# A change to a kernel

A Trainium2 kernel in raw Bass. Each change is traced through the code before it is run; then its result is given, and at the end why.

## The inputs

From the reference program:

~~~python
D_MODEL = 1024
BATCH = 1
SEQ = 1024
DEPTH = 2
D_PLE = 256
N_MIXERS = 2
GDN_HEADS = 8
GDN_DK = 128
GDN_DV = 128
GDN_CONV = 4
GDN_CHUNK = 64
GDN_QK = GDN_HEADS * GDN_DK
GDN_V = GDN_HEADS * GDN_DV
GDN_IN = 2 * GDN_QK + 2 * GDN_V + 2 * GDN_HEADS
FOX_HEADS = 16
FOX_DH = 64
FOX_BLOCK = 128
FOX_W = FOX_HEADS * FOX_DH
FOX_IN = 4 * FOX_W + FOX_HEADS
N_GDN = (DEPTH + 1) // 2
N_FOX = DEPTH // 2
DN_ALPHA = (2 * DEPTH) ** 0.25
DN_BETA = (8 * DEPTH) ** -0.25
LN_EPS = 1e-5
RMS_EPS = 1e-6
kernel_name = 'hybrid_gdn_fox_deepnorm_ple'
F32 = jnp.float32
_drawn_inputs = setup_inputs
def setup_inputs(seed: int = 0) -> dict:
    key = jax.random.key(seed)
    ks = jax.random.split(key, 20)
    nrm = jax.random.normal
    x = nrm(ks[0], (BATCH, SEQ, D_MODEL), F32)
    p = nrm(ks[1], (DEPTH, BATCH, SEQ, D_PLE), F32)
    ln_g = 1.0 + 0.02 * nrm(ks[2], (DEPTH, D_MODEL), F32)
    ln_b = 0.02 * nrm(ks[3], (DEPTH, D_MODEL), F32)
    ple_w_gate = nrm(ks[4], (DEPTH, D_MODEL, D_MODEL), F32) * D_MODEL ** -0.5
    ple_w_proj = nrm(ks[5], (DEPTH, D_PLE, D_MODEL), F32) * D_PLE ** -0.5
    gdn_w_in = nrm(ks[6], (N_GDN, D_MODEL, GDN_IN), F32) * D_MODEL ** -0.5
    gdn_conv_w = nrm(ks[7], (N_GDN, GDN_CONV, 2 * GDN_QK + GDN_V), F32) * GDN_CONV ** -0.5
    gdn_a_log = jnp.log(jax.random.uniform(ks[8], (N_GDN, GDN_HEADS), F32, 1.0, 16.0))
    dt = jnp.exp(jax.random.uniform(ks[9], (N_GDN, GDN_HEADS), F32, np.log(1e-3), np.log(1e-1)))
    gdn_dt_bias = dt + jnp.log(-jnp.expm1(-dt))
    gdn_norm_g = 1.0 + 0.02 * nrm(ks[10], (N_GDN, GDN_DV), F32)
    gdn_w_out = nrm(ks[11], (N_GDN, GDN_V, D_MODEL), F32) * (GDN_V ** -0.5) * DN_BETA
    fox_w_in = nrm(ks[12], (N_FOX, D_MODEL, FOX_IN), F32) * D_MODEL ** -0.5
    fox_b_f = jax.random.uniform(ks[13], (N_FOX, FOX_HEADS), F32, 1.0, 5.0)
    fox_q_norm_g = 1.0 + 0.02 * nrm(ks[14], (N_FOX, FOX_DH), F32)
    fox_k_norm_g = 1.0 + 0.02 * nrm(ks[15], (N_FOX, FOX_DH), F32)
    fox_w_out = nrm(ks[16], (N_FOX, FOX_W, D_MODEL), F32) * (FOX_W ** -0.5) * DN_BETA
    return {'x': x, 'p': p, 'ln_g': ln_g, 'ln_b': ln_b, 'ple_w_gate': ple_w_gate,
            'ple_w_proj': ple_w_proj, 'gdn_w_in': gdn_w_in, 'gdn_conv_w': gdn_conv_w,
            'gdn_a_log': gdn_a_log, 'gdn_dt_bias': gdn_dt_bias, 'gdn_norm_g': gdn_norm_g,
            'gdn_w_out': gdn_w_out, 'fox_w_in': fox_w_in, 'fox_b_f': fox_b_f,
            'fox_q_norm_g': fox_q_norm_g, 'fox_k_norm_g': fox_k_norm_g, 'fox_w_out': fox_w_out}
def setup_inputs(seed=0):
    import zlib
    import numpy as np
    out = dict(_drawn_inputs(seed))
    spreads = {}
    factors = {'gdn_norm_g': 8.0, 'fox_q_norm_g': 8.0, 'fox_k_norm_g': 8.0}
    for name, (base, spread) in spreads.items():
        noise = np.random.default_rng([zlib.crc32(name.encode()), seed]).standard_normal(out[name].shape)
        drawn = base * np.exp(spread * noise) if base else spread * noise
        out[name] = __import__('jax').numpy.asarray(drawn.astype(out[name].dtype))
    for name, factor in factors.items():
        out[name] = (out[name] * factor).astype(out[name].dtype)
    return out
~~~

## The kernel

This version passes the check below. Parts that the changes do not touch are left out, as marked.

~~~python
import numpy as np
from contextlib import ExitStack
import concourse.bass as bass
from concourse import mybir
F32 = mybir.dt.float32
F32R = mybir.dt.float32r
ALU = mybir.AluOpType
ACT = mybir.ActivationFunctionType
P = 128
D = 1024
T = 1024
KT = D // P
NT = T // P
HALF = 512
H = 8
DK = 128
TAPS = 4
BIG = 1e30
RMS_EPS = 1e-6
# ... lines 20 to 27 left out
    def sb(self, name, shape, dtype=F32):
        return self.enter_context(self.nc.sbuf_tensor(f"{self.name}_{name}", shape, dtype))
    def ps(self, name, shape):
        return self.enter_context(self.nc.psum_tensor(f"{self.name}_{name}", shape, F32))
    def sem(self, name):
        self.semaphores.append(self.nc.alloc_semaphore(f"{self.name}_{name}"))
        return self.semaphores[-1]
# ... lines 35 to 48 left out
    def __call__(self, instruction, signal=None, ends=True):
        if not ends:
            return
        sem = self.own if signal is None else signal
# ... lines 53 to 57 left out
        step(pool.affine_select(out=ap, in_=ap, compare_op=compare, fill=fill, base=base,
                                pattern=pattern, channel_multiplier=multiplier))
    step(pool.memset(c["ident"][:], 0.0))
    step(pool.affine_select(out=c["ident"][:], in_=c["ident"][:], compare_op=ALU.not_equal, fill=1.0, base=0,
                            pattern=[[-1, P]], channel_multiplier=1), ident_made)
# ... lines 63 to 71 left out
    step(pool.affine_select(out=view, in_=view, compare_op=ALU.not_equal, fill=-1.0, base=-1,
                            pattern=[[-2, P // 2]], channel_multiplier=1))
# ... lines 74 to 84 left out
def transpose_input(nc, x, c, xh, xl, after):
    with Phase(nc, "in") as ph:
        sb, ps, sem = ph.sb, ph.ps, ph.sem
# ... lines 88 to 125 left out
        def _(act):
            step = Step(act, act_step)
            for n in range(2 * NT):
                where, src = piece(n)
                act.wait_ge(x_turned, n + 1)
                step(act.activation(xh[where], src, ACT.Copy), high_made)
        @block.vector
        def _(dve):
            step = Step(dve, dve_step)
            for n in range(2 * NT):
                where, src = piece(n)
                dve.wait_ge(high_made, n + 1)
                step(dve.tensor_tensor(xl[where], src, xh[where].bitcast(F32), ALU.subtract), low_made)
def log_one_plus(dve, step, y, out, z2, series):
    step(dve.tensor_scalar(z2[:], y[:], 2.0, None, ALU.add))
    step(dve.reciprocal(out[:], z2[:]))
    step(dve.tensor_tensor(y[:], y[:], out[:], ALU.mult))
    step(dve.tensor_tensor(z2[:], y[:], y[:], ALU.mult))
    step(dve.tensor_scalar(series[:], z2[:], 2.0 / 17, None, ALU.mult))
    for odd in (15, 13, 11, 9, 7, 5, 3):
        step(dve.scalar_tensor_tensor(series[:], series[:], 2.0 / odd, z2[:], ALU.add, ALU.mult))
    step(dve.scalar_tensor_tensor(out[:], series[:], 2.0, y[:], ALU.add, ALU.mult))
# ... lines 148 to 153 left out
AT_FIRST = 8
AT_VALUES = 9
AT_LEVELS = 11
# ... lines 157 to 172 stand in the diff
AT_G_SUMS = 24
AT_G_ROWS = 28
def delta_net(nc, c, ring, ahead, after, xh, xl, gates, w_in, gate_bias, a_log_dram, conv_w, norm_g, g_rows_dram, qkvz_space, o_t):
    with Phase(nc, "gdn") as ph:
        sb, ps, sem = ph.sb, ph.ps, ph.sem
        w_raw = column_blocks(ring)
        w_hi = sb("w_hi", [P, 2, KT, P], F32R)
        w_lo = sb("w_lo", [P, 2, KT, P], F32R)
        raw = sb("raw", [P, 2, TAPS - 1 + T])
        qkvz = qkvz_space[:].rearrange("p (b n) t -> p b n t", b=2)
        g_rows = sb("g_bc", [P, T])
        lower = sb("lower", [P, T])
        inv = sb("inv", [P, T])
        inv_t = sb("inv_t", [P, T])
        att_t = sb("att_t", [P, T])
        y = sb("y", [P, 2, T // 4])
        k_rows = sb("k_rows", [P, T])
        v_rows = sb("v_rows", [P, T])
        eg = sb("eg", [P, T])
        squares = sb("squares", [P, T])
        rest = sb("rest", [P, P])
        v_new = sb("v_new", [P, P])
# ... lines 195 to 201 stand in the diff
        ab_hi, ab_lo = sb("ab_hi", [P, KT, 2 * H], F32R)[:], sb("ab_lo", [P, KT, 2 * H], F32R)[:]
        work = [by_head(o_t[:, 2, n * NT * H:(n + 1) * NT * H]) for n in range(6)]
        dt_bias, a_log = o_t[:, 3, 0:H], o_t[:, 3, H:2 * H]
        own_rows = o_t[0:NT * H, 4, 0:P]
        unit = [ps(f"unit{n}", [P, HALF]) for n in range(2)]
        w0, w1, w2 = ps("w0", [P, T]), ps("w1", [P, T]), ps("w2", [P, T])
        w_loaded = [sem(f"w_loaded{n}") for n in range(2)]
        g_loaded = sem("g_loaded")
        small = sem("taps_loaded")
        pool_step, act_step, dve_step = sem("gdn_pool_step"), sem("gdn_act_step"), sem("gdn_dve_step")
        w_high, w_low = sem("w_high"), sem("w_low")
# ... lines 213 to 218 stand in the diff
        k_turned, kd_made = sem("k_turned"), sem("kd_made")
        kk_made, qk_made, att_made = sem("kk_made"), sem("qk_made"), sem("att_made")
        q_decayed, inv2_made, inv2_turned, inv2_copied = sem("q_decayed"), sem("inv2_made"), sem("inv2_turned"), sem("inv2_copied")
# ... lines 222 to 225 left out
        gate_loaded, gate_high, gate_low = sem("gate_loaded"), sem("gate_high"), sem("gate_low")
        ab_product, ab_copied, ab_turned = sem("ab_product"), sem("ab_copied"), sem("ab_turned")
        exp_beta, exp_alpha, abs_made, g_made = sem("exp_beta"), sem("exp_alpha"), sem("abs_made"), sem("g_made")
# ... lines 229 to 234 stand in the diff
        def chunk(n):
            return slice(n * P, (n + 1) * P)
        @block.sync
        def _(sp):
# ... lines 239 to 243 left out
            sp.dma_start(ab_raw, w_in[:, 4 * H * DK:4 * H * DK + 2 * H].rearrange("(k p) n -> p k n", p=P)
# ... lines 245 to 271 left out
        def _(pool):
            step = Step(pool, pool_step)
            def low_part(j):
                pool.wait_ge(w_high, j + 1)
                step(pool.tensor_tensor(w_lo[:, j % 2], w_raw[:, j % 2], w_hi[:, j % 2].bitcast(F32),
                                        ALU.subtract), w_low)
            low_part(0)
            for it in range(H + 1):
                p = it - 1
# ... lines 281 to 291 stand in the diff
                        q = qkvz[:, p % 2, 0]
                        step(pool.tensor_tensor(q, q, eg[:], ALU.mult), q_decayed)
        @block.tensor
        def _(pe):
            def project(it, s):
                u, k = s // KT, s % KT
                n, j, half = 8 * it + u, 4 * it + u // 2, u % 2
                if k == 0:
                    pe.wait_ge(w_low, j + 1)
                    if n >= 2:
                        pe.wait_ge(unit_taken, n - 1)
                out, ts = unit[n % 2][:], slice(half * HALF, (half + 1) * HALF)
                pe.matmul(out, w_hi[:, j % 2, k, :], xh[:, k, ts], start=(k == 0), stop=False)
                pe.matmul(out, w_hi[:, j % 2, k, :], xl[:, k, ts], start=False, stop=False)
                mm = pe.matmul(out, w_lo[:, j % 2, k, :], xh[:, k, ts], start=False, stop=(k == KT - 1))
                if k == KT - 1:
                    mm.then_inc(unit_made, 1)
            def gate_work(s):
                if s == AT_GATES:
                    pe.wait_ge(gate_low, 1)
                    for half in range(2):
                        out, ts = w2[0:2 * H, half * HALF:(half + 1) * HALF], slice(half * HALF, (half + 1) * HALF)
                        for k in range(KT):
                            pe.matmul(out, ab_hi[:, k], xh[:, k, ts], start=(k == 0), stop=False)
                            pe.matmul(out, ab_hi[:, k], xl[:, k, ts], start=False, stop=False)
                            mm = pe.matmul(out, ab_lo[:, k], xh[:, k, ts], start=False, stop=(k == KT - 1))
                    mm.then_inc(ab_product, 1)
                if s == AT_GATES_TURNED:
                    pe.wait_ge(ab_copied, 1)
                    for n in range(NT):
                        mm = pe.transpose(w0[:, n * 2 * H:(n + 1) * 2 * H], ab_rows[:, chunk(n)],
                                          c["ident"][0:2 * H, 0:2 * H])
                    mm.then_inc(ab_turned, 1)
                if s == AT_G_SUMS:
                    pe.wait_ge(g_made, 1)
                    g = work[5].rearrange("p c h -> p (c h)")
                    pe.matmul(w1[:, 0:NT * H], c["tri"][:], g, start=True, stop=True)
                    pe.matmul(w1[:, HALF:HALF + NT * H], c["ones"][:], g, start=True, stop=True).then_inc(g_summed, 1)
# ... lines 330 to 333 left out
            def keep_warm(s):
                if s < AT_FIRST:
                    return
                if s == AT_FIRST:
                    pe.wait_ge(unit_taken, 8 * H)
                pe.matmul(unit[s % 2][:], w_hi[:, 0, 0, :], xh[:, 0, 0:HALF], start=True, stop=True)
            def column_sums(outs, src, signal):
                for half, out in enumerate(outs):
# ... lines 342 to 345 left out
                for n in chunks:
                    mm = pe.transpose(out[:, chunk(n)], src[:, chunk(n)], c["ident"][:])
                mm.then_inc(signal, 1)
# ... lines 349 to 355 stand in the diff
                        mm = pe.matmul(w2[:, chunk(n)], k[:, chunk(n)], k[:, chunk(n)], start=True, stop=True)
                    mm.then_inc(kk_made, 1)
                if s == AT_QK:
                    for n in range(NT):
                        mm = pe.matmul(w1[:, chunk(n)], k[:, chunk(n)], q[:, chunk(n)], start=True, stop=True)
# ... lines 361 to 365 left out
                if s == AT_KEYS:
                    if p:
                        pe.wait_ge(o_rms, p)
                    turn(w0, k, k_turned, range(NT))
                if s == AT_VALUES:
                    pe.wait_ge(v_ready, p + 1)
                    pe.wait_ge(att_made, p + 1)
# ... lines 373 to 380 stand in the diff
                    for g in range(2):
                        if what == 0:
                            if level == 0:
# ... lines 384 to 391 left out
                        if what == 1:
# ... lines 393 to 397 left out
                            for n in range(4):
                                mm = pe.matmul(w1[:, g * HALF + 64 * n:g * HALF + 64 * n + 64],
# ... lines 400 to 402 left out
                        if what == 2 and level < LEVELS - 1:
# ... lines 404 to 406 left out
                            turn(w0, inv_t, t_turned, range(4 * g, 4 * g + 4))
                n, what = (s - AT_CHUNKS) // 3, (s - AT_CHUNKS) % 3
                if 0 <= n < NT and s >= AT_CHUNKS:
                    if what == 0:
# ... lines 411 to 413 left out
                        pe.matmul(w0[:, chunk(n)], state[:, n % 2], q[:, chunk(n)], start=True, stop=False)
# ... lines 415 to 419 left out
                    if what == 2:
                        pe.wait_ge(vn_made, NT * p + n + 1)
                        pe.matmul(w1[:, 0:P], k_rows[:, chunk(n)], v_new[:], start=True, stop=True).then_inc(ds_made, 1)
                        pe.matmul(w0[:, chunk(n)], v_new[:], att_t[:, chunk(n)], start=False, stop=True
                                  ).then_inc(o_made, 1)
            for it in range(H + 1):
                for s in range(STEPS):
                    if it == 0:
                        gate_work(s)
                    if it < H:
                        project(it, s)
                    else:
# ... lines 432 to 443 stand in the diff
        def _(act):
            step = Step(act, act_step)
            def high_part(j):
# ... lines 447 to 452 left out
                step(act.activation(w_hi[:, j % 2], w_raw[:, j % 2], ACT.Copy), w_high)
            def take_unit(it, u):
                n, block_n, half = 8 * it + u, 3 * it + u // 2, u % 2
                act.wait_ge(unit_made, n + 1)
                if u >= 6:
                    if it >= 2:
                        act.wait_ge(o_done, it - 1)
                    step(act.activation(qkvz[:, it % 2, 3, half * HALF:(half + 1) * HALF], unit[n % 2][:], ACT.Copy),
                         unit_taken)
# ... lines 462 to 464 left out
                at = TAPS - 1 + half * HALF
                step(act.activation(raw[:, block_n % 2, at:at + HALF], unit[n % 2][:], ACT.Copy), unit_taken)
            def gate_work(s):
# ... lines 468 to 470 left out
                if s == AT_GATES_TURNED:
                    nc.scalar.preload_act_table_set("natural_log_exp_and_others")
                    act.wait_ge(ab_turned, 1)
                    turned = w0[:, 0:2 * NT * H].rearrange("p (c h) -> p c h", h=2 * H)
                    step(act.activation(work[0], turned[:, :, 0:H], ACT.Exp, scale=-1.0), exp_beta)
# ... lines 476 to 478 left out
                if s == AT_G_SUMS:
# ... lines 480 to 482 left out
                    step(act.activation(gates["last"][:], by_head(w1[:, HALF:HALF + NT * H]), ACT.Exp), g_exps)
# ... lines 484 to 486 left out
            def root(out, sums, signal, scale, bias):
                nc.scalar.preload_act_table_set("natural_log_exp_and_others")
                for half, part in enumerate(sums):
                    step(act.activation(out[:, half * HALF:(half + 1) * HALF], part, ACT.Ln, bias=bias,
                                        scale=scale))
                step(act.activation(out[:], out[:], ACT.Exp, scale=-0.5), signal)
            def own_work(h, s):
                q, k = qkvz[:, h % 2, 0], qkvz[:, h % 2, 1]
                if s == AT_SILU:
                    act.wait_ge(conv_made, 6 * h + 4)
# ... lines 497 to 511 stand in the diff
                    act.wait_ge(exponents, 2 * h + 2)
                    step(act.activation(att_t[:], att_t[:], ACT.Exp), decays)
                if s == AT_EG:
                    if h:
                        act.wait_ge(o_done, h)
                    step(act.activation(eg[:], g_rows[:], ACT.Exp), eg_made)
# ... lines 518 to 521 left out
            for it in range(H + 1):
                p = it - 1
                for s in range(STEPS):
# ... lines 525 to 529 left out
                        gate_work(s)
                    if it < H:
                        own_work(it, s)
                    if p < 0:
# ... lines 534 to 540 stand in the diff
                            step(act.activation(k_rows[:, chunk(n)], w0[:, chunk(n)], ACT.Copy,
                                                scale=gates["k_decay"][:, n, p:p + 1]),
                                 kd_made, n == NT - 1)
# ... lines 544 to 548 left out
                    if s == AT_VALUES:
                        act.wait_ge(v_turned, p + 1)
                        for n in range(NT):
                            step(act.activation(v_rows[:, chunk(n)], w1[:, chunk(n)], ACT.Copy,
                                                scale=gates["beta"][:, n, p:p + 1]),
                                 bv_made, n == NT - 1)
                    level, what = (s - AT_LEVELS) // 3, (s - AT_LEVELS) % 3
                    if 0 <= level < LEVELS - 1 and what == 2:
                        for g in range(2):
                            act.wait_ge(t_turned, 10 * p + 2 * level + g + 1)
                            step(act.activation(inv[:, g * HALF:(g + 1) * HALF], w0[:, g * HALF:(g + 1) * HALF],
                                                ACT.Copy), t_copied)
                    if s == AT_O_TAKE:
                        act.wait_ge(o_made, NT * p + NT // 2)
                        step(act.activation(o_t[:, p, 0:HALF], w0[:, 0:HALF], ACT.Copy), o_taken)
                    if s == AT_O_SQUARES:
                        act.wait_ge(o_made, NT * p + NT)
                        step(act.activation(o_t[:, p, HALF:T], w0[:, HALF:T], ACT.Copy), o_taken)
                        step(act.activation(eg[:], o_t[:, p], ACT.Square), o_squared)
                if it < H:
                    take_unit(it, 7)
                    v, z = qkvz[:, it % 2, 2], qkvz[:, it % 2, 3]
                    act.wait_ge(conv_made, 6 * it + 6)
                    step(act.activation(v, v, ACT.Silu), v_ready)
                    step(act.activation(z, z, ACT.Silu), z_ready)
        @block.vector
        def _(dve):
# ... lines 576 to 582 stand in the diff
            def gate_work(s):
                if s == AT_GATES_TURNED:
                    dve.wait_ge(exp_beta, 1)
                    step(dve.tensor_scalar(work[0], work[0], 1.0, None, ALU.add))
                    step(dve.reciprocal(gates["beta"][:], work[0]))
                    turned = w0[:, 0:2 * NT * H].rearrange("p (c h) -> p c h", h=2 * H)
                    step(dve.tensor_tensor(work[3], turned[:, :, H:2 * H],
                                           dt_bias.unsqueeze(1).to_broadcast([P, NT, H]), ALU.add))
                    step(dve.scalar_tensor_tensor(work[1], work[3], -1.0, work[3], ALU.mult, ALU.min), abs_made)
                    dve.wait_ge(exp_alpha, 1)
                    log_one_plus(dve, step, work[2], work[1], work[4], work[0])
                    step(dve.scalar_tensor_tensor(work[0], work[3], 0.0, work[1], ALU.max, ALU.add))
                    step(dve.scalar_tensor_tensor(work[5], work[0], -1.0,
                                                  a_log.unsqueeze(1).to_broadcast([P, NT, H]),
                                                  ALU.mult, ALU.mult), g_made)
                if s == AT_G_SUMS:
                    dve.wait_ge(g_summed, 1)
                    step(dve.tensor_copy(gates["g"][:], by_head(w1[:, 0:NT * H])), g_copied)
                    step(dve.tensor_tensor(work[0], by_head(w1[:, HALF:HALF + NT * H]), gates["g"][:], ALU.subtract),
                         g_copied)
                    dve.wait_ge(g_exps, 1)
                    step(dve.scalar_tensor_tensor(gates["neg_beta_eg"][:], gates["neg_beta_eg"][:], -1.0,
                                                  gates["beta"][:], ALU.mult, ALU.mult))
            def convolve(it, u, part):
                kind, half = u // 2, u % 2
                if part == 0:
                    dve.wait_ge(unit_taken, 8 * it + u + 1)
                src = raw[:, (3 * it + kind) % 2]
                out = qkvz[:, it % 2, kind, half * HALF:(half + 1) * HALF]
# ... lines 612 to 614 left out
                if part == 0:
                    step(dve.tensor_scalar(out, shifted, weight, None, ALU.mult))
                else:
                    step(dve.scalar_tensor_tensor(out, shifted, weight, out, ALU.mult, ALU.add),
# ... lines 619 to 632 left out
            def head_work(p, s):
                if s == AT_KK:
                    dve.wait_ge(kk_made, p + 1)
                    dve.wait_ge(decays, 2 * p + 1)
                    for g in range(2):
                        for n in range(4 * g, 4 * g + 4):
                            step(dve.scalar_tensor_tensor(lower[:, chunk(n)], w2[:, chunk(n)],
                                                          gates["beta"][:, n, p:p + 1], lower[:, chunk(n)],
                                                          ALU.mult, ALU.mult), None, n % 4 == 3)
                        four = slice(g * HALF, (g + 1) * HALF)
                        view = lambda ap: ap[:, four].rearrange("p (n t) -> p n t", n=4)
                        step(dve.tensor_tensor(view(inv), view(lower), c["odd_below"][:].unsqueeze(1).to_broadcast(
                            [P, 4, P]), ALU.mult))
                        step(dve.tensor_tensor(view(inv), view(inv), c["ident"][:].unsqueeze(1).to_broadcast(
                            [P, 4, P]), ALU.add), inv2_made)
                if s == AT_VALUES:
                    step(dve.memset(state[:, 0], 0.0), s_made)
                if s == AT_O_NORM:
                    dve.wait_ge(o_rms, p + 1)
                    dve.wait_ge(z_ready, p + 1)
                    step(dve.scalar_tensor_tensor(o_t[:, p], o_t[:, p], gain[:, 0:1], eg[:], ALU.mult, ALU.mult))
                    step(dve.tensor_tensor(o_t[:, p], o_t[:, p], qkvz[:, p % 2, 3], ALU.mult), o_done)
                if s == AT_QK:
                    dve.wait_ge(qk_made, p + 1)
                    dve.wait_ge(decays, 2 * p + 2)
                    step(dve.tensor_tensor(att_t[:, 0:HALF], w1[:, 0:HALF], att_t[:, 0:HALF], ALU.mult))
                    step(dve.tensor_tensor(att_t[:, HALF:T], w1[:, HALF:T], att_t[:, HALF:T], ALU.mult), att_made)
                level, what = (s - AT_LEVELS) // 3, (s - AT_LEVELS) % 3
                if 0 <= level < LEVELS:
                    for g in range(2):
                        four = slice(g * HALF, g * HALF + 256)
                        if what == 0:
                            dve.wait_ge(y_product, 12 * p + 2 * level + g + 1)
                            mask = c["level_mask"][:, level].unsqueeze(1).to_broadcast([P, 4, P // 2])
                            step(dve.tensor_tensor(y[:, g].rearrange("p (n t) -> p n t", n=4),
                                                   w2[:, four].rearrange("p (n t) -> p n t", n=4), mask, ALU.mult),
                                 y_made)
                        if what == 1:
                            dve.wait_ge(x_product, 12 * p + 2 * level + g + 1)
                            x = right_halves(inv_t[:, g * HALF:(g + 1) * HALF], level)
                            step(dve.tensor_tensor(x, x, as_blocks(w1[:, four], level), ALU.add), x_made)
                n, what = (s - AT_CHUNKS) // 3, (s - AT_CHUNKS) % 3
                if 0 <= n < NT and s >= AT_CHUNKS:
                    if what == 0:
                        dve.wait_ge(ks_made, NT * p + n + 1)
                        step(dve.scalar_tensor_tensor(rest[:], w2[:, 0:P], gates["neg_beta_eg"][:, n, p:p + 1],
                                                      v_rows[:, chunk(n)], ALU.mult, ALU.add), rest_made)
# ... lines 680 to 682 left out
                    if what == 2:
                        dve.wait_ge(ds_made, NT * p + n + 1)
                        step(dve.scalar_tensor_tensor(state[:, (n + 1) % 2], state[:, n % 2],
                                                      gates["last"][:, n, p:p + 1], w1[:, 0:P], ALU.mult, ALU.add),
# ... lines 687 to 698 left out
def mixer_out(nc, c, ring, ahead, after, o, turned, residual, w_out, ln_g, ln_b, w_hi, w_lo, x1, name):
    with Phase(nc, name) as ph:
        sb, ps, sem = ph.sb, ph.ps, ph.sem
# ... lines 702 to 708 left out
        rstd, eps = sb("rstd", [P, 2]), sb("eps", [P, 1])
# ... lines 710 to 861 left out
def gated_embedding(nc, c, ring, ahead, after, x1, p_emb, w_gate, w_proj, out_dram, xh, xl, stored, name):
    KP = p_emb.shape[1] // P
    with Phase(nc, name) as ph:
        sb, ps, sem = ph.sb, ph.ps, ph.sem
        RAW, KW = 2, KP + KT
        w_raw = ring
        w_hi, w_lo = sb("w_hi", [P, KW, D], F32R), sb("w_lo", [P, KW, D], F32R)
# ... lines 869 to 1049 left out
        def _(dve):
# ... lines 1051 to 1062 left out
            def add(t, half):
# ... lines 1064 to 1099 left out
FH = 16
DH = 64
PAIRS = FH // 2
# ... lines 1103 to 1105 left out
def fox_values(nc, c, ring, ahead, after, xh, xl, w_in, b_f, c_rows, values, gate_z):
    with Phase(nc, "fv") as ph:
        sb, ps, sem = ph.sb, ph.ps, ph.sem
        RAW, PANELS = 4, 4
        w_raw = value_blocks(ring)
        w_hi, w_lo = sb("w_hi", [P, 2, KT, HALF], F32R), sb("w_lo", [P, 2, KT, HALF], F32R)
# ... lines 1112 to 1146 left out
        def _(pe):
            def multiply(n, t, k):
# ... lines 1149 to 1151 left out
                pe.matmul(bank[t][:], xh[:, k, ts], w_hi[:, b, k], start=(k == 0), stop=False)
                pe.matmul(bank[t][:], xh[:, k, ts], w_lo[:, b, k], start=False, stop=False)
                mm = pe.matmul(bank[t][:], xl[:, k, ts], w_hi[:, b, k], start=False, stop=(k == KT - 1))
# ... lines 1155 to 1161 left out
            for n in range(1, PANELS):
                pe.wait_ge(w_low, (n + 1) * KT)
                for t in range(NT):
                    if n == 1 and t == 1:
                        pe.wait_ge(taken, NT)
                        pe.wait_ge(f_low, 1)
                        for k in range(KT):
                            for half in range(2):
                                out, ts = bank[NT - 2 + half][0:FH], slice(half * HALF, (half + 1) * HALF)
                                pe.matmul(out, f_hi[:, k], xh[:, k, ts], start=(k == 0), stop=False)
                                pe.matmul(out, f_hi[:, k], xl[:, k, ts], start=False, stop=False)
                                mm = pe.matmul(out, f_lo[:, k], xh[:, k, ts], start=False, stop=(k == KT - 1))
# ... lines 1174 to 1200 left out
        def _(act):
            step = Step(act, act_step)
            def high(m):
# ... lines 1204 to 1210 left out
                step(act.activation(w_hi[:, n % 2, k], w_raw[:, m % RAW], ACT.Copy), w_high)
# ... lines 1212 to 1238 left out
        def _(dve):
            step = Step(dve, dve_step)
            def low(m):
                n, k = m // KT, m % KT
                dve.wait_ge(w_high, m + 1)
                step(dve.tensor_tensor(w_lo[:, n % 2, k], w_raw[:, m % RAW], w_hi[:, n % 2, k].bitcast(F32),
# ... lines 1245 to 1251 left out
            step(dve.tensor_tensor(work[0][:], small_bank, bias[:].unsqueeze(1).to_broadcast([P, NT, FH]), ALU.add))
            step(dve.scalar_tensor_tensor(work[1][:], work[0][:], -1.0, work[0][:], ALU.mult, ALU.min), abs_made)
# ... lines 1254 to 1258 left out
            dve.wait_ge(c_summed, 1)
            step(dve.tensor_scalar(work[4][:], small_bank, -1.0, None, ALU.mult), c_ready)
            for m in range(3 * KT, PANELS * KT):
# ... lines 1262 to 1268 stand in the diff
def fox_attention(nc, c, ring, ahead, after, xh, xl, w_in, q_gain, k_gain, c_rows, values, gate_z):
    with Phase(nc, "fa") as ph:
        sb, ps, sem = ph.sb, ph.ps, ph.sem
        w_raw = column_blocks(ring)
        w_hi, w_lo = sb("w_hi", [P, 2, KT, P], F32R), sb("w_lo", [P, 2, KT, P], F32R)
        qk = sb("qk", [P, 2, 2, T])
        root = sb("root", [P, 2, T])
        decay = sb("decay", [P, 2, T])
        probs = sb("probs", [P, 3, T])
        probs_t = sb("probs_t", [P, 2, T])
# ... lines 1279 to 1282 left out
        eps = sb("eps", [P, 1])
        unit = [ps(f"unit{n}", [P, HALF]) for n in range(2)]
        scores, turned = ps("scores", [P, T]), ps("turned", [P, T])
# ... lines 1286 to 1291 left out
        w_high, w_low, unit_made, unit_taken = sem("w_high"), sem("w_low"), sem("unit_made"), sem("unit_taken")
        squared, summed, normed = sem("squared"), sem("summed"), sem("normed")
# ... lines 1294 to 1316 left out
        def _(sp):
# ... lines 1318 to 1321 left out
            for n, g in enumerate((q_gain, k_gain)):
# ... lines 1323 to 1325 left out
            for it in range(PAIRS + 1):
                if it >= 1:
                    for head in range(2):
# ... lines 1329 to 1334 left out
                        if it < PAIRS and 2 * it + head + 2 < 2 * PAIRS:
# ... lines 1336 to 1339 left out
            sp.wait_ge(w_low, 2 * PAIRS)
            after.start(sp)
        @block.gpsimd
        def _(pool):
            step = Step(pool, pool_step)
            step(pool.memset(eps[:], RMS_EPS))
# ... lines 1346 to 1352 left out
            for j in range(2 * PAIRS):
                pool.wait_ge(w_high, j + 1)
                step(pool.tensor_tensor(w_lo[:, j % 2], w_raw[:, j % 2], w_hi[:, j % 2].bitcast(F32),
                                        ALU.subtract), w_low)
        @block.tensor
        def _(pe):
            def project(it, s):
                u, k = s // KT, s % KT
                n, j, half = 4 * it + u, 2 * it + u // 2, u % 2
                if k == 0:
                    pe.wait_ge(w_low, j + 1)
                    if n >= 2:
                        pe.wait_ge(unit_taken, n - 1)
                out, ts = unit[n % 2][:], slice(half * HALF, (half + 1) * HALF)
                pe.matmul(out, w_hi[:, j % 2, k, :], xh[:, k, ts], start=(k == 0), stop=False)
                pe.matmul(out, w_hi[:, j % 2, k, :], xl[:, k, ts], start=False, stop=False)
                mm = pe.matmul(out, w_lo[:, j % 2, k, :], xh[:, k, ts], start=False, stop=(k == KT - 1))
                if k == KT - 1:
                    mm.then_inc(unit_made, 1)
            def score(p, n):
                head, i = item(n)
                m = ITEMS * p + n
                if n == 0:
                    pe.wait_ge(normed, p + 1)
# ... lines 1377 to 1381 left out
                for at in range(0, width, HALF):
                    end = min(width, at + HALF)
                    pe.matmul(place(n)[:, at:end], q, k[:, at:end], start=True, stop=(end < width))
# ... lines 1385 to 1396 left out
            def weigh(p, n):
# ... lines 1398 to 1402 left out
                    pe.wait_ge(result_used, m)
                col = (2 * p + head) * DH
                for b in range(i + 1):
# ... lines 1406 to 1415 stand in the diff
                for s in range(F_STEPS):
                    if it < PAIRS:
                        project(it, s)
                    if p < 0:
                        continue
                    if s == AT_SUMS:
                        for kind in range(2):
                            pe.wait_ge(squared, 2 * p + kind + 1)
# ... lines 1424 to 1429 left out
                            for half in range(2):
                                ts = slice(half * HALF, (half + 1) * HALF)
                                mm = pe.matmul(out[:, ts], halves[:], root[:, kind, ts], start=True, stop=True)
                            mm.then_inc(summed, 1)
# ... lines 1434 to 1443 stand in the diff
        def _(act):
            step = Step(act, act_step)
            def high_part(j):
# ... lines 1447 to 1452 left out
                step(act.activation(w_hi[:, j % 2], w_raw[:, j % 2], ACT.Copy), w_high)
            def take_unit(it, u):
                n = 4 * it + u
                act.wait_ge(unit_made, n + 1)
                step(act.activation(qk[:, it % 2, u // 2, u % 2 * HALF:(u % 2 + 1) * HALF], unit[n % 2][:], ACT.Copy),
                     unit_taken)
            high_part(0)
            act.wait_ge(ready, 1)
            for it in range(PAIRS + 1):
                p = it - 1
                for s in range(F_STEPS):
                    if it < PAIRS and s % 16 == 4 and 2 * it + s // 16 + 1 < 2 * PAIRS:
# ... lines 1465 to 1471 stand in the diff
                    if p < 0:
                        continue
                    if s == AT_SUMS:
                        nc.scalar.preload_act_table_set("natural_log_exp_and_others")
                        for kind in range(2):
                            act.wait_ge(summed, 2 * p + kind + 1)
                            step(act.activation(root[:, kind], (scores, turned)[kind][:], ACT.Ln, bias=eps[:, 0:1],
                                                scale=1.0 / DH))
                            step(act.activation(root[:, kind], root[:, kind], ACT.Exp, scale=-0.5), roots)
# ... lines 1481 to 1495 left out
                if it < PAIRS:
                    take_unit(it, 3)
                    step(act.activation(root[:, 1], qk[:, it % 2, 1], ACT.Square), squared)
        @block.vector
        def _(dve):
            step = Step(dve, dve_step)
            dve.wait_ge(small, 64)
            step(dve.tensor_scalar(gains[:, 0:1], gains[:, 0:1], DH ** -0.5, None, ALU.mult))
            for it in range(1, PAIRS + 1):
                p = it - 1
                for s in range(F_STEPS):
                    if s == AT_SUMS:
                        for kind in range(2):
                            dve.wait_ge(roots, 2 * p + kind + 1)
                            step(dve.scalar_tensor_tensor(qk[:, p % 2, kind], qk[:, p % 2, kind], gains[:, kind:kind + 1],
                                                          root[:, kind], ALU.mult, ALU.mult), normed if kind else None)
                    for e in items_of(s):
                        if e < ITEMS:
# ... lines 1514 to 1520 left out
                            step(dve.tensor_tensor_reduce(probs[:, m % 3, blocks(i)], place(e)[:, blocks(i)],
                                                          decay[:, head, blocks(i)], 1.0, -3e38, ALU.add, ALU.max,
                                                          peak), biased)
                            step(dve.tensor_scalar(peak, peak, -1.0, None, ALU.mult), topped)
                        n = e - LAG_TURN
                        if 0 <= n < ITEMS:
# ... lines 1527 to 1530 left out
                            at = HALF if i >= NT // 2 else 0
                            there = slice(at, (i + 1) * P)
                            step(dve.tensor_copy(probs_t[:, m % 2, there], turned[:, there]), flip_d)
                        n = e - LAG_OUT
                        if 0 <= n < ITEMS:
# ... lines 1536 to 1542 left out
                            step(dve.scalar_tensor_tensor(z, result[:, 0:DH], inverse, z, ALU.mult, ALU.mult),
                                 result_used)
def build_program(nc, a, out):
    g_rows = nc.dram_tensor("g_rows_scratch", (NT * H, P), F32, kind="Internal").ap()
    c_rows = nc.dram_tensor("c_rows_scratch", (NT * FH, P), F32, kind="Internal").ap()
    x2 = nc.dram_tensor("x2_scratch", (T, D), F32, kind="Internal").ap()
    with ExitStack() as ctx:
        x2_stored = ctx.enter_context(nc.semaphore("x2_stored"))
        output_stored = ctx.enter_context(nc.semaphore("output_stored"))
        sb = lambda n, s, d=F32: ctx.enter_context(nc.sbuf_tensor(n, s, d))
        c = {n: sb(n, [P, P]) for n in ("ident", "tri", "ones")}
        part_hi, part_lo = sb("part_hi", [P, KT, T], F32R), sb("part_lo", [P, KT, T], F32R)
        x1 = sb("x1", [P, NT, D])
# ... lines 1556 to 1559 left out
        def columns(w, starts):
            return [(column_blocks(ring)[:, n], w[:, at:at + P].rearrange("(k p) n -> p k n", p=P))
                    for n, at in enumerate(starts)]
        def rows(w):
            return [(ring[:, n], w[n * P:(n + 1) * P, :]) for n in range(2)]
        to_gdn = ahead("gdn", columns(gdn_in, (0, H * DK)))
        to_mix = [ahead(f"m{n}", rows(w)) for n, w in enumerate((a["gdn_w_out"][0], a["fox_w_out"][0]))]
# ... lines 1567 to 1570 left out
        with ExitStack() as gdn:
            sb1 = lambda n, s, d=F32: gdn.enter_context(nc.sbuf_tensor(n, s, d))
            o_t = sb1("o_t", [P, H, T])
            with ExitStack() as masks:
# ... lines 1575 to 1580 left out
                delta_net(nc, c, ring, to_gdn, to_mix[0], part_hi, part_lo, gates, gdn_in, a["gdn_dt_bias"][0],
                          a["gdn_a_log"][0], a["gdn_conv_w"][0], a["gdn_norm_g"][0], g_rows,
                          x1, o_t)
            mixer_out(nc, c, ring, to_mix[0], to_ple[0], o_t, False, a["x"][0], a["gdn_w_out"][0], a["ln_g"][0], a["ln_b"][0],
# ... lines 1585 to 1598 left out
def kernel(**inputs):
# ... lines 1600 to 1609 left out
    out = nc.dram_tensor("out_0_dram", (1, T, D), F32, kind="ExternalOutput").ap()
# ... lines 1611 to 1613 left out
~~~

## The check

Each version is built for the chip and then run in the instruction-level simulator with its race detector on. The run must end, and the outputs must be finite and agree with the reference within bounds. A version can fail by a data race, a semaphore race, a deadlock, NaN or inf, wrong values, a read of memory that it has not written, or a refusal by the build. The simulator fills memory that was never written with NaN and refuses most reads of bytes that still belong to an earlier tile.

## Change 1, to the kernel above

~~~diff
--- before.py
+++ after.py
@@ -157,16 +157,14 @@
 AT_CHUNKS = 29
 AT_O_TAKE = 41
 AT_SILU = 41
-AT_Q_SUMS = 44
-AT_Q_NORM = 48
-AT_K_SQUARES = 49
-AT_K_SUMS = 51
+AT_K_SUMS = 45
+AT_K_NORM = 49
+AT_Q_SQUARES = 51
 AT_O_SQUARES = 53
-AT_K_NORM = 54
 AT_DECAYS = 55
-AT_O_SUMS = 61
+AT_O_SUMS = 59
 AT_EXP = 60
-AT_O_NORM = 63
+AT_O_NORM = 62
 AT_EG = 63
 AT_GATES = 2
 AT_GATES_TURNED = 6
@@ -195,7 +193,7 @@
         state = sb("state", [P, 2, P])
         taps = sb("taps", [P, TAPS, 3 * H])
         gain = sb("gain", [P, 1])
-        eps, q_eps = sb("gdn_eps", [P, 1]), sb("q_eps", [P, 1])
+        eps, o_eps = sb("gdn_eps", [P, 1]), sb("o_eps", [P, 1])
         by_head = lambda ap: ap.rearrange("p (c h) -> p c h", h=H)
         ab_rows = o_t[0:2 * H, 0]
         ab_raw = o_t[:, 1, 0:KT * 2 * H].rearrange("p (k h) -> p k h", k=KT)
@@ -213,6 +211,7 @@
         unit_made, unit_taken, conv_made = sem("unit_made"), sem("unit_taken"), sem("conv_made")
         z_ready, v_ready, squared = sem("z_ready"), sem("v_ready"), sem("squared")
         v_turned, bv_made = sem("v_turned"), sem("bv_made")
+        o_added = sem("o_added")
         o_squared, o_summed, o_rms, o_done = sem("o_squared"), sem("o_summed"), sem("o_rms"), sem("o_done")
         summed, norms, normed = sem("summed"), sem("norms"), sem("normed")
         exponents, decays, eg_made = sem("exponents"), sem("decays"), sem("eg_made")
@@ -229,6 +228,8 @@
         g_summed, g_copied, g_turned, g_exps = sem("g_summed"), sem("g_copied"), sem("g_turned"), sem("g_exps")
         rows_made, g_out = sem("rows_made"), sem("g_out")
         block = ph.enter_context(nc.Block())
+        def q_squares(h):
+            return o_t[:, h + 1] if h + 1 < H else squares[:]
         def columns(j):
             head, kind = j // 4, j % 4
             return slice(kind * H * DK + head * DK, kind * H * DK + (head + 1) * DK)
@@ -281,11 +282,13 @@
                 for s in range(STEPS):
                     if it < H and s % 16 == 4 and 4 * it + s // 16 + 1 < 4 * H:
                         low_part(4 * it + s // 16 + 1)
-                    for kind, at in enumerate((AT_Q_NORM, AT_K_NORM)):
-                        if it < H and s == at:
-                            pool.wait_ge(norms, 2 * it + kind + 1)
-                            step(pool.tensor_tensor(qkvz[:, it % 2, kind], qkvz[:, it % 2, kind], squares[:], ALU.mult),
-                                 normed)
+                    if it < H and s == AT_K_NORM:
+                        k = qkvz[:, it % 2, 1]
+                        pool.wait_ge(norms, it + 1)
+                        step(pool.tensor_tensor(k, k, squares[:], ALU.mult), normed)
+                    if 0 <= p < H and s == AT_O_SQUARES:
+                        pool.wait_ge(o_squared, p + 1)
+                        step(pool.tensor_tensor(eg[:], eg[:], q_squares(p), ALU.add), o_added)
                     if 0 <= p < H and s == AT_QK:
                         pool.wait_ge(qk_made, p + 1)
                         pool.wait_ge(eg_made, p + 1)
@@ -349,7 +352,7 @@
             def head_work(p, s):
                 q, k, v = (qkvz[:, p % 2, n] for n in range(3))
                 if s == AT_KK:
-                    pe.wait_ge(normed, 2 * p + 2)
+                    pe.wait_ge(normed, p + 1)
                     if p:
                         pe.wait_ge(s_made, 9 * p)
                     for n in range(NT):
@@ -373,8 +376,8 @@
                     turn(w1, v, v_turned, range(NT))
                 if s == AT_O_SUMS:
                     if p + 1 < H:
-                        pe.wait_ge(norms, 2 * p + 4)
-                    pe.wait_ge(o_squared, p + 1)
+                        pe.wait_ge(norms, p + 2)
+                    pe.wait_ge(o_added, p + 1)
                     column_sums((w0[:, 0:HALF], w0[:, HALF:T]), eg, o_summed)
                 level, what = (s - AT_LEVELS) // 3, (s - AT_LEVELS) % 3
                 if 0 <= level < LEVELS:
@@ -432,12 +435,9 @@
                         keep_warm(s)
                     if it >= 1:
                         head_work(it - 1, s)
-                    if it < H and s in (AT_Q_SUMS, AT_K_SUMS):
-                        kind = int(s == AT_K_SUMS)
-                        pe.wait_ge(squared, 2 * it + kind + 1)
-                        if kind:
-                            pe.wait_ge(norms, 2 * it + 1)
-                        elif it:
+                    if it < H and s == AT_K_SUMS:
+                        pe.wait_ge(squared, it + 1)
+                        if it:
                             pe.wait_ge(o_taken, 2 * it - 1)
                         column_sums((w1[:, HALF:T], w0[:, 0:HALF]), squares, summed)
         @block.scalar
@@ -497,15 +497,15 @@
                     step(act.activation(q, q, ACT.Silu))
                     step(act.activation(k, k, ACT.Silu))
                     if h:
-                        act.wait_ge(normed, 2 * h)
-                    step(act.activation(squares[:], q, ACT.Square), squared)
-                if s == AT_K_SQUARES:
-                    act.wait_ge(normed, 2 * h + 1)
+                        act.wait_ge(normed, h)
                     step(act.activation(squares[:], k, ACT.Square), squared)
-                if s in (AT_Q_SUMS, AT_K_SUMS):
-                    act.wait_ge(summed, 2 * h + int(s == AT_K_SUMS) + 1)
-                    kind = int(s == AT_K_SUMS)
-                    root(squares, (w1[:, HALF:T], w0[:, 0:HALF]), norms, (DK, 1.0)[kind], (q_eps, eps)[kind][:, 0:1])
+                if s == AT_K_SUMS:
+                    act.wait_ge(summed, h + 1)
+                    root(squares, (w1[:, HALF:T], w0[:, 0:HALF]), norms, 1.0, eps[:, 0:1])
+                if s == AT_Q_SQUARES:
+                    if h == H - 1:
+                        act.wait_ge(normed, H)
+                    step(act.activation(q_squares(h), q, ACT.Square, scale=DK * RMS_EPS ** 0.5))
                 if s == AT_EXP:
                     act.wait_ge(exponents, 2 * h + 1)
                     step(act.activation(lower[:], lower[:], ACT.Exp, scale=-1.0), decays)
@@ -534,7 +534,7 @@
                         continue
                     if s == AT_O_SUMS:
                         act.wait_ge(o_summed, p + 1)
-                        root(eg, (w0[:, 0:HALF], w0[:, HALF:T]), o_rms, 1.0 / DK, eps[:, 0:1])
+                        root(eg, (w0[:, 0:HALF], w0[:, HALF:T]), o_rms, 1.0 / DK, o_eps[:, 0:1])
                     if s == AT_KEYS:
                         act.wait_ge(k_turned, p + 1)
                         for n in range(NT):
@@ -576,7 +576,7 @@
             step = Step(dve, dve_step)
             step(dve.memset(raw[:, :, 0:TAPS - 1], 0.0))
             step(dve.memset(eps[:], RMS_EPS))
-            step(dve.memset(q_eps[:], RMS_EPS * DK))
+            step(dve.memset(o_eps[:], RMS_EPS * RMS_EPS * DK))
             dve.wait_ge(gate_high, 1)
             step(dve.tensor_tensor(ab_lo, ab_raw, ab_hi.bitcast(F32), ALU.subtract), gate_low)
             dve.wait_ge(small, 16 * (TAPS + 1))
@@ -1262,7 +1262,7 @@
                 low(m)
 F_STEPS = 32
 AT_SUMS = 1
-AT_Q_SQUARES = 20
+AT_QUERY_SQUARES = 20
 AT_ITEMS = 7
 ITEMS = 2 * NT
 LAG_TURN, LAG_OUT = 2, 3
@@ -1406,10 +1406,6 @@
                     mm = pe.matmul(result[:, 0:DH], probs_t[:, m % 2, b * P:(b + 1) * P], values[:, b, col:col + DH],
                                    start=(b == 0), stop=(b == i))
                 mm.then_inc(result_made, 1)
-            def keep_warm(it):
-                if it == PAIRS:
-                    pe.wait_ge(unit_taken, 4 * PAIRS)
-                    pe.matmul(unit[0][:], w_hi[:, 0, 0, :], xh[:, 0, 0:HALF], start=True, stop=True)
             pe.wait_ge(ready, 1)
             for it in range(PAIRS + 1):
                 p = it - 1
@@ -1434,10 +1430,8 @@
                     for e in items_of(s):
                         if e < ITEMS:
                             score(p, e)
-                            keep_warm(it)
                         if 0 <= e - LAG_TURN < ITEMS:
                             turn(p, e - LAG_TURN)
-                            keep_warm(it)
                         if 0 <= e - LAG_OUT < ITEMS:
                             weigh(p, e - LAG_OUT)
         @block.scalar
@@ -1465,7 +1459,7 @@
                         high_part(2 * it + s // 16 + 1)
                     if it < PAIRS and s % 8 == 0 and s:
                         take_unit(it, s // 8 - 1)
-                    if it < PAIRS and s == AT_Q_SQUARES:
+                    if it < PAIRS and s == AT_QUERY_SQUARES:
                         if it:
                             act.wait_ge(normed, it)
                         step(act.activation(root[:, 0], qk[:, it % 2, 0], ACT.Square), squared)
~~~

### Trace

1. The diff, hunk by hunk.
 - Constants: Q sums 44 and K sums 51 become one, K sums at 45, K norm 49, Q squares 51, O sums 59, O norm 62.
 - `q_eps` becomes `o_eps`, the same [P,1] fp32.
 - Semaphore `o_added` is new.
 - `q_squares(h)` names plane `o_t[:, h + 1]`, or `squares` for h = 7.
 - Pool normalises only k, and adds `q_squares(p)` into `eg` at 53.
 - PE: KK waits `normed` p+1. O sums waits `norms` p+2 and `o_added`. The column sums of `squares` run once, into w1 bank 1 and w0 bank 0.
 - ACT: one square of k, one root, and a scaled square of q. The O root takes `o_eps`.
 - DVE: a memset of `o_eps`.
 - Fox: a constant is renamed, and `keep_warm` with its `unit_taken` wait is removed.

2. Is the arithmetic still the reference's? Before, q was multiplied by (DK·Σq² + DK·eps)^-½. Call the inverse of that factor s, so s² = DK(Σq² + eps). Everything from q to o is linear: the q·k product, `q * eg`, and the state product. The unnormalised output is therefore o' = s·o. The norm o·(Σo²/DK + eps)^-½ equals o'·(Σo'²/DK + eps·s²)^-½. The extra term is eps·DK·Σq² + eps²·DK. The code adds (DK·eps^½·q)² before the sum, and the root multiplies by 1/DK, giving DK·eps·Σq². The bias is `RMS_EPS * RMS_EPS * DK`. Both terms match exactly. The scale 0.128 is applied before Square, as the Trainium skill's ScalarE page gives `func(scale * in + bias)`. The bias 1.28e-10 is a normal fp32 number, and Ln receives positive sums.

3. Does the k root keep its values? Old kind 1 had scale 1.0 and `eps`; the new call is `norms, 1.0, eps[:, 0:1]`. It is the same.

4. Who else uses plane h+1 when ACT writes it at it = h, s = 51?
 - h = 0, plane 1: `ab_raw` occupies columns 0 to 127. DVE reads it for `gate_low`. PE waits `gate_low` at s = 2, later issues the transposes that raise `ab_turned`, and ACT waits `ab_turned` at s = 6. The read is before the write.
 - h = 1, plane 2: `work`, 384 columns. The gate sums run at s = 24 of trip 0. PE's read of `work[5]` raises `g_summed`. DVE's uses precede its convolutions of trip 1, and ACT waits `conv_made` 10 in trip 1.
 - h = 2, plane 3: `dt_bias` and `a_log` were read by DVE in trip 0, so the same chain covers them.
 - h = 3, plane 4: `own_rows` fed the row work near s = 28 of trip 0. Its DMA waits are in left-out lines; ACT's waits on `exponents` in trips 0 to 2 follow use of the loaded rows.
 - Planes 5 to 7 have no scratch in the printed declarations.

5. Is the plane replaced before Pool reads it? For h = 3: written at trip 3, s = 51; read by Pool at trip 4, s = 53; overwritten by the take of head 4 at trip 5, s = 41. In trip 4 ACT takes into plane 3 and squares q into plane 5. Pool's read raises `o_added` 4, PE waits that at 59, ACT waits `o_summed` 4, and only then reaches trip 5. The order is closed.

6. Is the write complete before that read? It signals ACT's own semaphore through `Step`. The body of `Step` is partly left out, but the constructor is given an own semaphore, and chains such as `root` read the preceding write in place through it. Pool waits `o_squared` p+1, raised by a later ACT step. The chain holds under that helper.

7. The last head: `squares` holds k's inverse root until Pool multiplies at s = 49 of trip 7. ACT executes `if h == H - 1: act.wait_ge(normed, H)`, and `normed` reaches 8 exactly there. PE's column-sum read ended before `summed` 8. In trip 8 own work is off, so `squares` stays intact until Pool reads it at s = 53.

8. Counts. `squared`, `summed`, `norms` and `normed` each rise once per head. First: PE waits `squared` 1, ACT `summed` 1, Pool `norms` 1, PE `normed` 1. Head 4: 5, 5, 5, 5. Head 7: 8, 8, 8, 8. ACT's reuse of `squares` at s = 41 waits `normed` h, the preceding head. O sums for p = 3 wait `norms` 5, raised at s = 45 of trip 4; p = 7 skips it, since only eight exist.

9. PSUM at s = 45: PE writes w0 bank 0 and w1 bank 1. `o_taken` 2·it−1 covers the first half of output p: for it = 1 it is 1, for it = 7 it is 13. Chunk 5 is then in w0 bank 1, and the state product in w1 bank 0. At 59 both banks of w0 are rewritten; ACT's k root is behind `norms`, and its second take is behind `o_squared` and so `o_added`. The next AT_KEYS waits `o_rms`. No two engines share a bank unordered.

10. Is `q` read safely by ACT at 51? Its next writer is Pool's `q * eg` in the following trip, behind `eg_made`, which ACT raises at 63 after the square. PE's raw q needs ACT's Silu: Silu, square of k, `summed`, `norms`, `normed` form the chain. No reader still expects a normalised q.

11. Is `eg` contended? Pool's earlier read of it raises `q_decayed` before the outputs that ACT awaits. ACT squares into it, Pool adds behind `o_squared`, PE sums behind `o_added`, ACT's root follows `o_summed`, DVE multiplies behind `o_rms`, and ACT's exponential at 63 waits `o_done` h. Each handover has a semaphore. The Pool add has three SBUF operands, which GpSimd may access.

12. Could the moved waits close a cycle? Pool at 53 needs ACT 53, which needs PE 52 (chunk 7: 29 + 21 + 2). Pool issued its low part at 52 already, so PE's next trip has its weights. PE 59 needs Pool 53; ACT 59 needs PE 59; DVE 62 needs ACT 59; ACT 63 needs DVE 62. ACT 60 needs `exponents`, whose placement is left out, but ACT now reaches 59 before that wait, so a DVE wait on `o_rms` could not block it. Every arrow points back in step order.

13. `eps` and `o_eps` are set at the head of the DVE program; ACT's first root follows `conv_made` 4. `q_eps` has no printed reader left.

14. In fox, the removed wait guarded only the dummy write to `unit[0]`. Real scores wait `normed`. No count depended on the dummy matmuls. The rename prevents the later global 20 from replacing 51, and its one printed use is renamed too.

15. Weighing: no fault was found. The riskiest new access is the q square parked in a future output plane; it is closed by `pe.wait_ge(o_added, p + 1)` together with ACT's `o_summed` wait. The left-out scratch waits leave some doubt. The forecast is that the run ends with matching values.

Verdict before the run: it passes the check (chance of passing: 88 in 100).

### Result

The version passed the check.

## Why change 1 passed

A near version failed with a data race:

~~~text
RaceCondition: Single-core race (core 0)
READ(x1) without proper synchronization with prior op WRITE(x1) which is DVE instruction #42, but this READ is only synchronized with DVE instructions through #24.
[cut]
~~~

From that version to this one:

~~~diff
--- before.py
+++ after.py
@@ -1263,5 +1263,5 @@
 F_STEPS = 32
 AT_SUMS = 1
-AT_Q_SQUARES = 20
+AT_QUERY_SQUARES = 20
 AT_ITEMS = 7
 ITEMS = 2 * NT
@@ -1460,5 +1460,5 @@
                     if it < PAIRS and s % 8 == 0 and s:
                         take_unit(it, s // 8 - 1)
-                    if it < PAIRS and s == AT_Q_SQUARES:
+                    if it < PAIRS and s == AT_QUERY_SQUARES:
                         if it:
                             act.wait_ge(normed, it)
~~~

The new q square is easiest to break by its name. `delta_net` looks up `AT_Q_SQUARES` when it is called, after the whole module has been read. In the near version the later module line `AT_Q_SQUARES = 20` therefore replaces the 51 set above. ACT would then square q at s = 20, ahead of the `AT_SILU` step (41) with its `act.wait_ge(conv_made, 6 * h + 4)`. At that point q may still be under convolution by DVE.

The failing message fits. `qkvz` is a view of `x1`, and a READ of `x1` is ordered only through DVE #24 while the write is #42. The reader is likely ACT's `ACT.Square` of q and the writer likely a `convolve` step; the message names neither the reading engine nor the code lines.

The passing version has `AT_QUERY_SQUARES = 20` and tests that name in the fox loop, so the name in `delta_net` keeps 51. ACT then reads q after the convolution wait and after its own Silu. Python's late lookup of module names decides the case, as the code shows; no skill page is needed. The parked squares stay ordered by `o_added` and `o_summed`, and the q scale cancels through the added term and `o_eps`.

On a chip. No chip run of this version is shown, and a pass in the simulator leaves that open.

The trace in hindsight. Step 14 decided it: "The rename prevents the later global 20 from replacing 51". Step 10 names q's next writer, Pool's `q * eg` behind `eg_made`; ACT's `conv_made` wait and its own Silu of q come before s = 51 and make it a safe place to read q. Step 15 ranks the parked square as the riskiest access, whereas the near run shows the shared name was the sharper risk. The recount holds: scale 0.128, bias 1.28e-10, `conv_made` 10 for h = 1, `o_taken` 1 and 13, and chunk 7 ending at s = 52. Steps 4, 6 and 12 rested partly on left-out lines: the row work, the body of `Step` and the place of `exponents`. The pass settles those doubts for the simulator only.

To carry over. When a change adds or renames a module-level step constant in a Python kernel builder, search the whole module for a later assignment of that name, and trace the loop with the last value assigned before the builder function is called.
